# A change to a kernel

A Trainium2 kernel in raw Bass. Each change is traced through the code before it is run; then its result is given, and at the end why.

## The inputs

From the reference program:

~~~python
D_MODEL = 1024
BATCH = 1
SEQ = 128
DEPTH = 2
DEC_BATCH = 1
DEC_SEQ = 512
PAST_LEN = 128
GRID_W = 64
N_EVEN = (DEPTH + 1) // 2
N_ODD = DEPTH // 2
N_MOD = 6
RMS_EPS = 1e-6
ROPE_THETA = 10000.0
NEG_INF = -1e30
Q_BLOCK = 128
CONV_DIM = 512
CONV_W = 3
HEAD_DIM_B = 64
N_HEADS_B = 8
N_KV_B = 2
WINDOW = 128
BAND_BLOCK = 128
EVEN_IN = 3 * CONV_DIM + (N_HEADS_B + 2 * N_KV_B) * HEAD_DIM_B
EVEN_OUT = CONV_DIM + N_HEADS_B * HEAD_DIM_B
N_HEADS_C = 8
Q_LORA = 384
KV_LORA = 256
NOPE_C = 64
ROPE_C = 32
V_DIM_C = 64
MLA_SCALE = (NOPE_C + ROPE_C) ** -0.5
CHUNK = 128
N_GROUPS_D = 4
GROUP_DIM_D = 128
D_D = N_GROUPS_D * GROUP_DIM_D
ODD_IN = Q_LORA + KV_LORA + ROPE_C + 2 * D_D
ODD_OUT = N_HEADS_C * V_DIM_C + D_D
PEER_HEADS = 8
PEER_DK = 256
N_KEYS = 128
N_EXPERTS = N_KEYS * N_KEYS
PEER_TOPK = 16
PEER_BLOCK = 128
kernel_name = "hybrid_diffusion_prefix_step"
~~~

The reference program's inputs, by name, type and shape:

~~~text
x_prompt: float32 [1, 128, 1024]
x_sample: float32 [1, 512, 1024]
cache_attn_k: float32 [1, 1, 128, 2, 64]
cache_attn_v: float32 [1, 1, 128, 2, 64]
cache_mla_ckv: float32 [1, 1, 128, 256]
cache_mla_krope: float32 [1, 1, 128, 32]
c: float32 [1, 1024]
c_ctx: float32 [1024]
w_mod: float32 [2, 1024, 6144]
b_mod: float32 [2, 6144]
g_norm1: float32 [2, 1024]
g_norm2: float32 [2, 1024]
ev_w_in: float32 [1, 1024, 2304]
ev_conv_w: float32 [1, 3, 512]
ev_sink: float32 [1, 8]
ev_w_out: float32 [1, 1024, 1024]
od_w_in: float32 [1, 1024, 1696]
od_g_qnorm: float32 [1, 384]
od_w_uq: float32 [1, 384, 768]
od_g_kvnorm: float32 [1, 256]
od_w_ukv: float32 [1, 256, 1024]
od_g_sgu: float32 [1, 512]
od_w_spatial: float32 [1, 4, 128, 128]
od_b_spatial: float32 [1, 4, 128]
od_w_out: float32 [1, 1024, 1024]
peer_wq: float32 [2, 1024, 2048]
peer_subkeys: float32 [2, 8, 2, 128, 128]
peer_u: float32 [2, 16384, 1024]
peer_v: float32 [2, 16384, 1024]
g_final: float32 [1024]
~~~

## The kernel

This version passes the check below. Parts that the changes do not touch are left out, as marked.

~~~python
import concourse.bass as bass
from concourse import mybir
from contextlib import ExitStack
P = 128
D, KD = 1024, 8
NP_TOK, NL_TOK = 128, 512
T, NT = 640, 5
HALF = 320
NKEY, PICKS = 128, 128
NH = 8
EPS = 1e-6
SCALE_B, SCALE_C = 64.0 ** -0.5, 96.0 ** -0.5
SPLIT, FOUND = 8, 8
GROUP = 4
NEG = -1.0e30
def plan():
    chunks, products = [], []
    def add(layer, kind, n, made=1, size=1024, together=False):
        first = len(products)
        for i in range(n):
            if not together:
                first = len(products)
            if not together or i == n - 1:
                products.extend([(layer, kind, i, j, len(chunks)) for j in range(made)])
            chunks.append((layer, kind, i, size, first, first + made))
    add(0, "in", 18)
    add(0, "out", 8)
    add(0, "wq", 16)
    add(0, "u", 128)
    add(0, "v", 128, made=0)
    add(1, "dzv", 4, made=3, together=True)
    add(1, "in", 10)
    add(1, "ukv_v", 1, made=3)
    add(1, "head", 8, made=2, size=3 * 96 + 2 * 128)
    add(1, "out", 8)
    add(1, "wq", 16)
    add(1, "u", 128)
    add(1, "v", 128, made=0)
    return chunks, products
CHUNKS, PRODUCTS = plan()
def slots():
    slot, before, loads, had = [], [], [], {}
    start = {l: next(n for n, c in enumerate(CHUNKS) if c[:2] == (l, "u")) for l in range(2)}
    for n, chunk in enumerate(CHUNKS):
        w = (n - start[chunk[0]]) % SPLIT
        last, count = had.get(w, (None, 0))
        slot.append(w)
        before.append(last)
        loads.append(count + 1)
        had[w] = n, count + 1
    return slot, before, loads
SLOT, BEFORE, LOADS = slots()
def chunk_at(layer, kind):
    return next(n for n, c in enumerate(CHUNKS) if c[0] == layer and c[1] == kind)
def product_at(layer, kind):
    return next(n for n, c in enumerate(PRODUCTS) if c[0] == layer and c[1] == kind)
def build(nc, a):
    F, R, U32, BF = mybir.dt.float32, mybir.dt.float32r, mybir.dt.uint32, mybir.dt.bfloat16
    ALU, ACT, AX = mybir.AluOpType, mybir.ActivationFunctionType, mybir.AxisListType
    ctx = ExitStack()
    with ctx:
        slab_bytes = 212 * 1024 - 4480
        slab = ctx.enter_context(nc.sbuf_tensor("slab", [P, slab_bytes // 4], F))
        base = nc.sbuf_base - slab_bytes
        end = [base]
        def at(name, shape, off, dt=F):
            return nc.alloc_sbuf_tensor_at(name, shape, dt, offset=off)
        def sb(name, shape, dt=F):
            size = 4
            for n in shape[1:]:
                size *= n
            if dt == BF:
                size //= 2
            off = end[0]
            end[0] += (size + 31) // 32 * 32
            return at(name, shape, off, dt)
        def sem(name):
            return ctx.enter_context(nc.semaphore(name))
        SPOTS = NKEY * P * NL_TOK
        BY_DVE = 10
        FIRST_MOD = 16
        x = sb("x", [P, KD, T])
        act_at = end[0]
        a_hi = sb("a_hi", [P, KD, T], R)
        a_lo = sb("a_lo", [P, KD, T], R)
        w_hi = sb("w_hi", [P, SPLIT, 1024], R)
        w_in = sb("w_in", [P, SPLIT, 1024])
        w_lo = at("w_lo", [P, SPLIT, 1024], end[0] - SPLIT * 4096, R)
        ident = sb("ident", [P, P])
        ones = sb("ones", [P, P])
        iota = sb("iota", [P, P])
        iota_b = sb("iota_b", [P, P], BF)
        mask_at = end[0]
        mask = sb("mask", [P, 384])
        perm = sb("perm", [P, P])
        rope_at = end[0]
        rope = sb("rope", [P, 2, NL_TOK])
        mod = sb("mod", [P, 2, 48, 2])
        b_mod = sb("b_mod", [P, 2, 48])
        g_norm = sb("g_norm", [P, 5, KD])
        gain = sb("gain", [P, 4, KD, 2])
        mod_v = sb("mod_v", [P, 3, 2])
        sink = sb("sink", [P, NH])
        conv_w = sb("conv_w", [P, 4, 3])
        g_small = sb("g_small", [P, 5])
        stat = sb("stat", [P, 4, 8])
        ss = sb("ss", [P, 8])
        c_cols = sb("c_cols", [P, KD, 2])
        tok = sb("tok", [P, 1])
        tokens, asides = sb("tokens", [P, NT - 1]), sb("asides", [P, NT - 1])
        tmp_at = end[0]
        tmp = sb("tmp", [P, 2, T])
        rstd = sb("rstd", [P, T])
        picks = at("picks", [P, 3, NT, PICKS], tmp_at)
        a_out_at = end[0]
        a_out = sb("a_out", [P, 2, T])
        work = end[0]
        room = base + slab_bytes - work
        assert room >= 62464, room
        y = at("y", [P, KD, T], work)
        kT = at("kT", [P, 768], work + 20480)
        vt = at("vt", [P, 6, P], work + 23552)
        u_pad = at("u_pad", [P, 648], work + 26624)
        gate_c = at("gate_c", [P, T], work + 29216)
        conv = at("conv", [P, 642], work + 31776)
        s_sb = at("s_sb", [P, 4, 512], work + 36416)
        pt_sb = at("pt_sb", [P, 2, 512], work + 44608)
        vv = at("vv", [P, NT, 512], work + 20480)
        vt1 = at("vt1", [P, 6, 512], work + 20480)
        cq = at("cq", [P, 3, T], work + 32768)
        ckv = at("ckv", [P, 2, T], work + 40448)
        ckv_old = at("ckv_old", [P, 2, P], work + 45568)
        kr = at("kr", [32, T], work + 46592)
        kr_rope = at("kr_rope", [32, 2, NL_TOK], work + 49152)
        p_sb = at("p_sb", [P, 2, T], work + 46592)
        pt1 = at("pt1", [P, T], work + 51712)
        ws_t = at("ws_t", [P, 4, P], work)
        b_s = at("b_s", [1, 4, P], work + 2048)
        g_sgu = at("g_sgu", [P, 512], work + 4096)
        cq_hi = at("cq_hi", [P, 3, T], act_at, R)
        cq_lo = at("cq_lo", [P, 3, T], act_at + 7680, R)
        ckv_hi = at("ckv_hi", [P, 2, 768], act_at + 15360, R)
        ckv_lo = at("ckv_lo", [P, 2, 768], act_at + 21504, R)
        k_head = at("k_head", [96, 2, 768], act_at + 27648)
        q_head = at("q_head", [96, 2, T], act_at + 33792)
        c_all = at("c_all", [P, 2, D], work + 54272)
        w_mod = at("w_mod", [P, BY_DVE, D], act_at)
        w_mod0 = at("w_mod0", [P, FIRST_MOD - BY_DVE, D], work)
        w_mod_b = at("w_mod_b", [P, 2, D], work + 36416)
        w_mod_d = [at(f"w_mod_d{i}", [P, D], (work + 49152, tmp_at)[i]) for i in range(2)]
        w_mod_c = at("w_mod_c", [P, 3, D], work + 20480)
        w_mod_v = [at(f"w_mod_v{i}", [P, D], act_at + 32768 + 4096 * i) for i in range(2)]
        w_mod_u = at("w_mod_u", [P, 4, D], work + 16384)
        unread_u = at("unread_u", [P, 2, D], work + 32768)
        unread = at("unread", [P, D], a_out_at)
        scores = at("scores", [P, NT, 16, NKEY], work)
        subk = at("subk", [P, 16, NKEY], work + 40960)
        cand = at("cand", [P, NH, 16, 16], work + 40960)
        top_v = at("top_v", [P, 16, 16], work + 49152)
        top_i = at("top_i", [P, 16, 16], work + 50176, U32)
        top_f = at("top_f", [P, 16, 16], work + 51200)
        best = at("best", [P, NH, 16], work + 52224)
        place = at("place", [P, NH, 16], work + 52736, U32)
        part_i = at("part_i", [P, NH, 16], work + 53248, U32)
        part_f = at("part_f", [P, NH, 16], work + 53760)
        gate_v = at("gate_v", [P, NT - 1, PICKS], work + 8192)
        spot_i = at("spot_i", [P, NT - 1, PICKS], work + 10240, U32)
        spot, repeated = at("spot", [P, PICKS], work + 49152), at("repeated", [P, PICKS], work + 49664)
        aside, some = at("aside", [P, PICKS], work + 50176), at("some", [P, PICKS], work + 50688)
        same = at("same", [P, 16 * 112], work + 40960)
        zeros = [at(f"zeros{l}", [P, NL_TOK], work + (34368, 54272)[l]) for l in range(2)]
        ag = at("ag", [P, 4, 2, NL_TOK], work)
        p_his = at("p_his", [P, SPLIT, NL_TOK], act_at, R)
        p_los = at("p_los", [P, SPLIT, NL_TOK], act_at + 16384, R)
        found = at("found", [P, FOUND, D], work + 16384)
        total = at("total", [P, D], a_out_at)
        unread_v = at("unread_v", [P, D], tmp_at)
        where = at("where", [P, 2, PICKS], work + 45056)
        where_i = at("where_i", [P, 2, PICKS], rope_at, U32)
        pick_act = at("pick_act", [P, PICKS], rope_at + 1024)
        part_now = at("part_now", [P, 8], rope_at + 1536)
        p_out = [at("p_out0", [P, 512], mask_at), at("p_out1", [P, 512], rope_at + 2048)]
        l_out = [at(f"l_out{i}", [P, NL_TOK], a_out_at + 2048 * i) for i in range(2)]
        gate_d = [nc.dram_tensor(f"gate_d{l}", (SPOTS + NL_TOK * PICKS, 1), F, kind="Internal").ap() for l in range(2)]
        gate_rows = [t[0:SPOTS].rearrange("(c p t) o -> c p (t o)", c=NKEY, p=P) for t in gate_d]
        act_p = [nc.dram_tensor(f"act_p{l}", (NKEY * P * NP_TOK, 1), F, kind="Internal").ap() for l in range(2)]
        act_p_rows = [t.rearrange("(t e) o -> t (e o)", t=NP_TOK) for t in act_p]
        acc = [ctx.enter_context(nc.psum_tensor(f"acc{i}", [P, 2, 512], F)) for i in range(2)]
        aux = [ctx.enter_context(nc.psum_tensor(f"aux{i}", [P, 2, 512], F)) for i in range(2)]
        const_in = sem("const_in")
        const1_in, cache_in, cache1_in = sem("const1_in"), sem("cache_in"), sem("cache1_in")
        raw_in = [sem(f"raw_in{i}") for i in range(SPLIT)]
        hi_done, lo_done, slot_ready = sem("hi_done"), sem("lo_done"), sem("slot_ready")
        made = sem("made")
        taken = [sem(f"taken{i}") for i in range(2)]
        mod_in = [sem(f"mod_in{i}") for i in range(FIRST_MOD)]
        mod_b_in = [sem(f"mod_b_in{i}") for i in range(2)]
        mod_d_in = [sem(f"mod_d_in{i}") for i in range(2)]
        mod_c_in = [sem(f"mod_c_in{i}") for i in range(3)]
        x_in, ones_in, c_cols_in, c_ready = sem("x_in"), sem("ones_in"), sem("c_cols_in"), sem("c_ready")
        mod_pe_used = sem("mod_pe_used")
        mod_used, silu_ready = sem("mod_used"), sem("silu_ready")
        mod_v_in = [sem(f"mod_v_in{i}") for i in range(2)]
        mod_u_in, mod_u_used = [sem(f"mod_u_in{i}") for i in range(4)], sem("mod_u_used")
        mod_v_used, mod_v_sum, c_in = sem("mod_v_used"), sem("mod_v_sum"), sem("c_in")
        dve_step, modulated = sem("dve_step"), sem("modulated")
        sq_ready, sq_used = sem("sq_ready"), sem("sq_used")
        var_ready, rstd_ready = sem("var_ready"), sem("rstd_ready")
        h_ready, hi_ready, lo_ready = sem("h_ready"), sem("hi_ready"), sem("lo_ready")
        rope_done, rope_applied = sem("rope_done"), sem("rope_applied")
        s_done, s_read = sem("s_done"), sem("s_read")
        neg_ready, e_ready, p_ready = sem("neg_ready"), sem("e_ready"), sem("p_ready")
        pt_done, pt_ready, pv_done, pv_read = sem("pt_done"), sem("pt_ready"), sem("pv_done"), sem("pv_read")
        state_out = sem("state_out")
        mix_done, mix_read, vv_ready = sem("mix_done"), sem("mix_read"), sem("vv_ready")
        conv_ready, ss_ready, ss_inv, ss_root = sem("conv_ready"), sem("ss_ready"), sem("ss_inv"), sem("ss_root")
        lat_norm, lat_hi, lat_lo, kr_ready = sem("lat_norm"), sem("lat_hi"), sem("lat_lo"), sem("kr_ready")
        sc_done, sc_read = sem("sc_done"), sem("sc_read")
        subk_in = sem("subk_in")
        shifted, exp_done, picks_ready = sem("shifted"), sem("exp_done"), sem("picks_ready")
        zero_ready, zero_out = sem("zero_ready"), [sem(f"zero_out{l}") for l in range(2)]
        spots_ready, spots_out = sem("spots_ready"), [sem(f"spots_out{t}") for t in range(NT - 1)]
        a_st = [sem(f"a_stored{i}") for i in range(2)]
        ag_in = [sem(f"ag_in{i}") for i in range(4)]
        p_made, p_hi, p_lo = sem("p_made"), sem("p_hi"), sem("p_lo")
        v_done, v_taken, v_sum = sem("v_done"), sem("v_taken"), sem("v_sum")
        hi_v, lo_v, where_ready = sem("hi_v"), sem("lo_v"), sem("where_ready")
        found_in = [sem(f"found_in{i}") for i in range(FOUND)]
        act_in = [sem(f"act_in{i}") for i in range(2)]
        made_p, taken_p = sem("made_p"), sem("taken_p")
        p_st = [sem(f"p_stored{i}") for i in range(2)]
        part_ready, added, total_turned = sem("part_ready"), sem("added"), sem("total_turned")
        y_ready, y_out = sem("y_ready"), sem("y_out")
        block = ctx.enter_context(nc.Block())
        N_CONST, N_CONST1 = 10, 5
        MODS_U = 16
        MODS_AT = 14 * SPLIT
        MODS_LATE = 8
        MODS_B, MODS_D, MODS_C = range(16, 26), range(26, 32), range(32, 40)
        B_BESIDE, D_BESIDE = range(1, 6), (8, 9, 11, 12, 14, 16)
        C_BESIDE = {25: (0, 5), 26: (5, 6), 27: (6, 7), 28: (7, 8)}
        D_AT = (4, 10, 12, 19, 21, 28)
        LATE = SPLIT
        SPLIT_BOTH = NKEY - LATE + NKEY
        ROUTED = (1, 2, 3, 4, 0)
        EXP_AT = (12, 32, 56, 80, 104)
        ZEROS = 16
        OUT = {l: product_at(l, "out") for l in range(2)}
        WQ = {l: product_at(l, "wq") for l in range(2)}
        UM = {l: product_at(l, "u") for l in range(2)}
        IN = {l: product_at(l, "in") for l in range(2)}
        DZV = product_at(1, "dzv")
        UKV, HEAD = product_at(1, "ukv_v"), product_at(1, "head")
        UC = {l: chunk_at(l, "u") for l in range(2)}
        VC = {l: chunk_at(l, "v") for l in range(2)}
        A_ALL = (NKEY // 2, NKEY // 2)
        BODIES = NKEY // SPLIT
        NUNIT = NT * NH
        OCTETS = PICKS // 8
        FOURS = NKEY // GROUP
        V_BANKS = [(b, h) for b in ("aux1", "aux0", "acc0", "acc1") for h in range(2)]
        ADDS = [("latent", k) for k in range(4)] + [("prompt", k) for k in range(4)] + \
               [(side, k) for k in range(4, KD) for side in ("latent", "prompt")]
        SQ = [0, 8, 16, 24, 27, 29, 37]
        CONV_FIRST, CONV_EVERY = 2, 3
        MIXED_AT = [34, 35, 36, 37, 38, 39, 40]
        UNITS0 = [(j, s, b) for j in range(4) for s in range(2) for b in range(NT)]
        def local(b):
            lo, hi = max(1, b - 1), min(4, b + 1)
            return lo + 1, hi - lo + 1
        def key_tiles(b):
            return [1] if b == 0 else [0] + [local(b)[0] + c for c in range(local(b)[1])]
        def s_bank(u):
            return aux[0][:, u % 2, :]
        def conv_done(v):
            c = CONV_FIRST + v // CONV_EVERY
            return c if v >= 0 and v % CONV_EVERY == CONV_EVERY - 1 and c < 12 else None
        def keys_of(b):
            return P if b == 0 else P + local(b)[1] * P
        def halves(t):
            return t.rearrange("p (h t) -> p h t", h=2)
        def wait(eng, s, value):
            if not isinstance(value, int) or value > 0:
                eng.wait_ge(s, value)
        def has_taken(eng, m):
            eng.wait_ge(taken[m % 2], m // 2 + 1)
        def split_by_pool(n):
            return n + 1 - SPLIT_BOTH * CHUNKS[n][0]
        def input_by_both(l, c):
            return SPLIT_BOTH * l + c - LATE + 1
        def value_by_both(l, c):
            return SPLIT_BOTH * l + NKEY - LATE + c + 1
        def last_use(n):
            layer, kind, i, size, first, past = CHUNKS[n]
            if kind == "v":
                return v_done, NKEY * layer + i + 1
            if kind == "u":
                return made_p, NKEY // GROUP * layer + i // GROUP + 1
            return made, past
        def v_bank(dt):
            name, h = V_BANKS[dt]
            return {"aux1": aux[1], "aux0": aux[0], "acc0": acc[0], "acc1": acc[1]}[name][:, h, :]
        def landing(slot, size=1024):
            return w_in[:, slot, 0:size]
        def source(n):
            layer, kind, i, size = CHUNKS[n][:4]
            if kind in ("u", "v"):
                return a[kind][layer, i]
            if kind == "wq":
                return a["wq"][layer, i]
            if kind == "head":
                return a["head"][i]
            if kind == "dzv":
                return a["in1"][i]
            if kind == "in" and layer == 1:
                return a["in1"][4 + i]
            if kind == "ukv_v":
                return a["ukv_v"]
            return a[f"{kind}{layer}"][i]
        @block.sync
        def _(sp):
            def load_chunk(n):
                if BEFORE[n] is not None:
                    sp.wait_ge(*last_use(BEFORE[n]))
                sp.dma_start(landing(SLOT[n], CHUNKS[n][3]), source(n)).then_inc(raw_in[SLOT[n]], 16)
            for n in range(2):
                load_chunk(n)
            for n in range(BY_DVE):
                if n < FIRST_MOD - BY_DVE:
                    sp.dma_start(w_mod0[:, n], a["w_mod0"][n]).then_inc(mod_in[BY_DVE + n], 16)
                sp.dma_start(w_mod[:, n], a["w_mod"][0, n]).then_inc(mod_in[n], 16)
            def used(tile):
                return tile + 1 - (FIRST_MOD - BY_DVE)
            for l in range(2):
                for n in range(0 if l else 1, len(CHUNKS)):
                    if CHUNKS[n][0] == l and CHUNKS[n][1] not in ("u", "v"):
                        if n >= 2:
                            load_chunk(n)
                        if l == 0 and n in B_BESIDE:
                            for k in MODS_B[2 * (n - 1):2 * n]:
                                if n > 1:
                                    sp.wait_ge(mod_used, used(k - 2))
                                sp.dma_start(w_mod_b[:, k % 2], a["w_mod"][0, k]).then_inc(mod_b_in[k % 2], 16)
                        if l == 0 and n in D_BESIDE:
                            i = D_BESIDE.index(n)
                            if i == 0:
                                sp.wait_ge(lo_ready, KD)
                            if i >= 2:
                                sp.wait_ge(mod_used, used(MODS_D[i - 2]))
                            sp.dma_start(w_mod_d[i % 2][:], a["w_mod"][0, MODS_D[i]]).then_inc(mod_d_in[i % 2], 16)
                        if l == 0 and n in C_BESIDE:
                            for i in range(*C_BESIDE[n]):
                                if i == 0:
                                    sp.wait_ge(pv_done, NUNIT)
                                    sp.wait_ge(conv_ready, 4)
                                    sp.wait_ge(state_out, 32)
                                if i >= 3:
                                    sp.wait_ge(mod_used, used(MODS_C[i - 3]))
                                sp.dma_start(w_mod_c[:, i % 3], a["w_mod"][0, MODS_C[i]]).then_inc(mod_c_in[i % 3], 16)
                def load_inputs(i, u):
                    if isinstance(i, int) and i == 0:
                        sp.wait_ge(*last_use(BEFORE[UC[l] + u]))
                    else:
                        sp.wait_ge(made_p, FOURS * l + u // GROUP - 1 + 2 * i)
                    sp.dma_start(landing(u), a["u"][l, bass.ds(u + SPLIT * i, 1)].rearrange("o p n -> (o p) n"))\
                      .then_inc(raw_in[u], 16)
                def load_modulation(t):
                    if t >= 4:
                        sp.wait_ge(mod_u_used, t - 3)
                    rows = a["w_mod"][0, 40 + t] if t < MODS_LATE else a["w_mod"][1, t - MODS_LATE]
                    sp.dma_start(w_mod_u[:, t % 4, :], rows).then_inc(mod_u_in[t % 4], 16)
                for u in range(SPLIT):
                    load_inputs(0, u)
                with sp.Fori(1, MODS_AT // SPLIT if l == 0 else BODIES) as i:
                    for u in range(SPLIT):
                        load_inputs(i, u)
                if l == 0:
                    sp.wait_ge(shifted, NT)
                    for t in range(4):
                        load_modulation(t)
                    for c in range(MODS_AT, NKEY):
                        load_inputs(c // SPLIT, c % SPLIT)
                        load_modulation(c - MODS_AT + 4)
                    for t in range(NKEY - MODS_AT + 4, MODS_LATE + MODS_U):
                        load_modulation(t)
                def load_values(c, u):
                    slot = u
                    sp.dma_start(landing(slot), a["v"][l, bass.ds(c, 1)].rearrange("o p n -> (o p) n"))\
                      .then_inc(raw_in[slot], 16)
                def load_ag(c, u):
                    if not (isinstance(c, int) and c < 4):
                        sp.wait_ge(p_lo, NKEY * l + c - 3)
                    for w, rows in enumerate((a["act_s"][l, bass.ds(c, 1), :, P:T], gate_rows[l][bass.ds(c, 1)])):
                        sp.dma_start(ag[:, u % 4, w], rows.rearrange("o p n -> (o p) n")).then_inc(ag_in[u % 4], 16)
                for u in range(GROUP):
                    sp.wait_ge(*last_use(BEFORE[VC[l] + u]))
                    load_values(u, u)
                for t in range(NT - 1):
                    sp.wait_ge(spots_out[t], 16 * PICKS * (l + 1))
                for s in range(2):
                    sp.wait_ge(a_st[s], 16 * (A_ALL[s] * l + SPLIT // 2))
                for u in range(GROUP):
                    load_ag(u, u)
                for u in range(GROUP, SPLIT):
                    sp.wait_ge(*last_use(BEFORE[VC[l] + u]))
                    load_values(u, u)
                for s in range(2):
                    sp.wait_ge(a_st[s], 16 * A_ALL[s] * (l + 1))
                if l == 0:
                    for u in range(2):
                        sp.dma_start(w_mod_v[u][:], a["w_mod"][1, MODS_U + u]).then_inc(mod_v_in[u], 16)
                for u in range(GROUP, SPLIT):
                    load_ag(u, u)
                with sp.Fori(1, BODIES) as i:
                    for u in range(SPLIT):
                        load_ag(u + SPLIT * i, u)
                        sp.wait_ge(v_done, NKEY * l - SPLIT + u + 1 + SPLIT * i)
                        load_values(u + SPLIT * i, u)
                        if l == 0 and u in (0, 4):
                            sp.wait_ge(mod_v_used, 2 * i + u // 4 - 1)
                            sp.dma_start(w_mod_v[u // 4][:], a["w_mod"][1, bass.ds(MODS_U + u // 4 + 2 * i, 1)]
                                         .rearrange("o p n -> (o p) n")).then_inc(mod_v_in[u // 4], 16)
            for k in range(KD):
                sp.wait_ge(y_ready, k + 1)
                sp.dma_start(a["y"][:, k, :], y[:, k, :]).then_inc(y_out, 16)
            sp.wait_ge(y_out, 16 * KD)
            sp.wait_ge(state_out, 16 * 4)
        @block.gpsimd
        def _(pool):
            def low(count, slot, size):
                pool.wait_ge(hi_done, count)
                pool.tensor_tensor(w_lo[:, slot, 0:size], landing(slot, size),
                                   w_hi[:, slot, 0:size].bitcast(F), ALU.subtract).then_inc(lo_done, 1)
            def split_chunk(n):
                slot, size = SLOT[n], CHUNKS[n][3]
                pool.wait_ge(raw_in[slot], 16 * LOADS[n])
                pool.tensor_copy(w_hi[:, slot, 0:size], landing(slot, size)).then_inc(hi_done, 1)
                low(split_by_pool(n), slot, size)
            def split_loop(l):
                first = UC[l]
                with pool.Fori(0, LATE // SPLIT) as i:
                    for u in range(SPLIT):
                        n = first + u
                        pool.wait_ge(raw_in[u], 16 * LOADS[n] + 16 * i)
                        pool.sem_inc(slot_ready, 1)
                        pool.tensor_copy(w_hi[:, u, :], landing(u)).then_inc(hi_done, 1)
                        low(split_by_pool(n) + SPLIT * i, u, 1024)
            rows_of_v = a["v"].rearrange("l c p n -> (l c p) n")
            def fetch_row(l, k):
                if PICKS * l + k >= FOUND:
                    pool.wait_ge(added, PICKS * l + k - FOUND + 1)
                pool.indirect_dma_start(found[:, k % FOUND, :], None, rows_of_v,
                                        bass.IndirectOffsetOnAxis(ap=where_i[:, 0, k:k + 1], axis=0))\
                    .then_inc(found_in[k % FOUND], 16)
            def fetch_act(l, k):
                pool.indirect_dma_start(pick_act[:, k:k + 1], None, act_p[l],
                                        bass.IndirectOffsetOnAxis(ap=where_i[:, 1, k:k + 1], axis=0))\
                    .then_inc(act_in[k // 4 % 2], 16)
            def values_of(l):
                pool.wait_ge(where_ready, l + 1)
                for t in range(NT - 1):
                    pool.wait_ge(spots_out[t], 16 * PICKS * (l + 1))
                for k in range(FOUND):
                    fetch_row(l, k)
                for k in range(2):
                    pool.wait_ge(p_st[k], 16 * FOURS // 2 * (l + 1))
                for k in range(PICKS):
                    if k % 4 == 0 and k >= 8:
                        pool.wait_ge(part_ready, 2 * OCTETS * l + k // 4 - 1)
                    if k % 4 == 0:
                        for j in range(k, k + 4):
                            fetch_act(l, j)
                    if k >= FOUND:
                        fetch_row(l, k)
            def scatter_gates(l):
                pool.wait_ge(zero_out[l], 16 * ZEROS)
                for n in range(NT - 1):
                    pool.wait_ge(spots_ready, (NT - 1) * l + n + 1)
                    for k in range(PICKS):
                        pool.indirect_dma_start(gate_d[l], bass.IndirectOffsetOnAxis(ap=spot_i[:, n, k:k + 1], axis=0),
                                                gate_v[:, n, k:k + 1], None).then_inc(spots_out[n], 16)
            pool.memset(zeros[0][:], 0.0).then_inc(zero_ready, 1)
            for l in range(2):
                if l:
                    pool.wait_ge(mod_v_used, 48 - MODS_U)
                    pool.memset(zeros[1][:], 0.0).then_inc(zero_ready, 1)
                for n in range(len(CHUNKS)):
                    if CHUNKS[n][0] == l and CHUNKS[n][1] not in ("u", "v"):
                        if n == 2:
                            pool.wait_ge(lo_ready, KD)
                        split_chunk(n)
                split_loop(l)
                scatter_gates(l)
                values_of(l)
        @block.tensor
        def _(pe):
            def begin(m):
                pe.wait_ge(lo_done, split_by_pool(PRODUCTS[m][4]))
                if m >= 2:
                    pe.wait_ge(taken[m % 2], m // 2)
                return acc[m % 2], SLOT[PRODUCTS[m][4]]
            def linear_step(out, w, width, k, kt, hi, lo, n, off=0):
                wh = w_hi[:, w, off + k * width:off + (k + 1) * width]
                wl = w_lo[:, w, off + k * width:off + (k + 1) * width]
                pe.matmul(out, wh, hi[:, k, n], start=(k == 0), stop=False)
                pe.matmul(out, wh, lo[:, k, n], start=False, stop=False)
                return pe.matmul(out, wl, hi[:, k, n], start=False, stop=(k == kt - 1))
            def linear(out, w, width, kt, hi, lo, n, off=0):
                for k in range(kt):
                    mm = linear_step(out, w, width, k, kt, hi, lo, n, off)
                return mm
            def by_feature(m, width=P, kt=KD, hi=a_hi, lo=a_lo, cols=HALF, off=0):
                bank, w = begin(m)
                for h in range(2):
                    mm = linear(bank[0:width, h, 0:cols], w, width, kt, hi, lo,
                                slice(h * cols, (h + 1) * cols), off)
                mm.then_inc(made, 1)
            def conv_steps():
                for m in range(IN[0] + 6 + CONV_FIRST, IN[0] + 18):
                    bank, w = begin(m)
                    for h in range(2):
                        for k in range(KD):
                            mm = linear_step(bank[:, h, 0:HALF], w, P, k, KD, a_hi, a_lo,
                                             slice(h * HALF, (h + 1) * HALF))
                            if h == 1 and k == KD - 1:
                                mm.then_inc(made, 1)
                            yield
            def by_feature_pair(m, ready):
                pair = [begin(m), begin(m + 1)]
                for k in range(KD):
                    pe.wait_ge(lo_ready, ready + k + 1)
                    for bank, w in pair:
                        for h in range(2):
                            mm = linear_step(bank[:, h, 0:HALF], w, P, k, KD, a_hi, a_lo,
                                             slice(h * HALF, (h + 1) * HALF))
                        if k == KD - 1:
                            mm.then_inc(made, 1)
            def by_token(m, tiles, width, kt=KD, hi=a_hi, lo=a_lo, weights=None, ready=None):
                bank, w = begin(m)
                flat = bank[:].rearrange("p a n -> p (a n)")
                weights = weights or (lambda t, k: t[:, w, k * width:(k + 1) * width])
                order = [(j, k) for j in range(len(tiles)) for k in range(kt)]
                if ready is not None:
                    order.sort(key=lambda jk: jk[1])
                for j, k in order:
                    if ready is not None and j == 0:
                        pe.wait_ge(lo_ready, ready + k + 1)
                    n = slice(tiles[j] * P, tiles[j] * P + P)
                    out = flat[:, j * width:(j + 1) * width]
                    pe.matmul(out, hi[:, k, n], weights(w_hi, k), start=(k == 0), stop=False)
                    pe.matmul(out, lo[:, k, n], weights(w_hi, k), start=False, stop=False)
                    mm = pe.matmul(out, hi[:, k, n], weights(w_lo, k), start=False, stop=(k == kt - 1))
                mm.then_inc(made, 1)
            norms = [0]
            def norm_sum(k, tiles=KD):
                i = norms[0]
                if k == 0 and i:
                    pe.wait_ge(var_ready, i)
                q = SQ[i] + k
                pe.wait_ge(sq_ready, q + 1)
                for h in range(2):
                    mm = pe.matmul(aux[0][:, h, 0:HALF], ones[:], tmp[:, q % 2, h * HALF:(h + 1) * HALF],
                                   start=(k == 0), stop=(k == tiles - 1), skip_group_check=True)
                mm.then_inc(sq_used, 1)
                if k == tiles - 1:
                    norms[0] += 1
            def norm_sums(tiles=KD):
                for k in range(tiles):
                    norm_sum(k, tiles)
            def rope_turn(i, m, src, rows=P):
                has_taken(pe, m)
                if i >= 2:
                    pe.wait_ge(rope_applied, i - 1)
                pe.matmul(aux[1][0:rows, i % 2, :], perm[0:rows, 0:rows], src, start=True, stop=True)\
                  .then_inc(rope_done, 1)
            def scores_of(u):
                j, s, b = UNITS0[u]
                rows = slice(64 * s, 64 * s + 64)
                if u >= 2:
                    pe.wait_ge(s_read, u - 1)
                q = y[rows, 4 + j, b * P:(b + 1) * P]
                bank = s_bank(u)
                if b == 0:
                    pe.matmul(bank[:, 0:P], q, kT[rows, P:2 * P], start=True, stop=True).then_inc(s_done, 1)
                else:
                    lo, n = local(b)
                    pe.matmul(bank[:, 0:P], q, kT[rows, 0:P], start=True, stop=True)
                    pe.matmul(bank[:, P:P + n * P], q, kT[rows, lo * P:(lo + n) * P], start=True, stop=True)\
                      .then_inc(s_done, 1)
            pe.wait_ge(ones_in, 16)
            pe.wait_ge(c_ready, 1)
            def modulate_columns(tile):
                pe.wait_ge(mod_in[BY_DVE + tile], 16)
                for kt in range(KD):
                    mm = pe.matmul(aux[1][:, 0, 2 * tile:2 * tile + 2], w_mod0[:, tile, kt * P:(kt + 1) * P],
                                   c_cols[:, kt, :], start=(kt == 0), stop=(kt == KD - 1))
                mm.then_inc(mod_pe_used, 1)
            for tile in range(3):
                modulate_columns(tile)
            norm_sums()
            for tile in range(3, FIRST_MOD - BY_DVE):
                modulate_columns(tile)
            by_feature_pair(IN[0], 0)
            for m in range(IN[0] + 2, IN[0] + 6):
                if m == IN[0] + 5:
                    by_token(m, range(NT), P)
                else:
                    by_feature(m)
            for i in range(5):
                rope_turn(i, IN[0] + i, y[:, 4 + i, NP_TOK:T] if i < 4 else kT[:, 2 * P:6 * P])
            for m in range(IN[0] + 6, IN[0] + 6 + CONV_FIRST):
# ... lines 612 to 674 left out
                def latent_steps(m0, w, taken_value, split, split_value):
                    pe.wait_ge(split, split_value)
                    pe.wait_ge(taken[m0 % 2], taken_value)
                    for k in range(KD):
                        mm = linear_step(acc[0][:, m0 % 2, :], w, P, k, KD, a_hi, a_lo, slice(P, T))
                        if k == KD - 1:
                            mm.then_inc(made, 1)
                        yield
# ... lines 683 to 704 left out
                def by_pool(c):
                    return split_by_pool(UC[l] + c)
                def by_both(c):
                    return input_by_both(l, c)
                def early(i):
                    for c in (0, GROUP):
                        four_chunks(c, i, SPLIT, lo_done, by_pool)
                def late(i):
                    for c in (LATE, LATE + GROUP):
                        four_chunks(c, i, SPLIT, lo_v, by_both)
# ... lines 715 to 719 left out
                def value_step(dt, u, start, stop):
                    w = u
                    wh, wl = w_hi[:, w, dt * P:(dt + 1) * P], w_lo[:, w, dt * P:(dt + 1) * P]
                    pe.matmul(v_bank(dt), wh, p_his[:, u, :], start=start, stop=False)
                    pe.matmul(v_bank(dt), wh, p_los[:, u, :], start=False, stop=False)
                    return pe.matmul(v_bank(dt), wl, p_his[:, u, :], start=False, stop=stop)
                def chunk_ready(i, u):
                    pe.wait_ge(p_lo, NKEY * l + u + 1 + SPLIT * i)
                    pe.wait_ge(lo_v, value_by_both(l, u) + SPLIT * i)
# ... lines 729 to 813 left out
            def head_turn(h):
                has_taken(pe, HEAD + 2 * h)
                pe.matmul(acc[1][0:96, 0, :], perm[0:96, 0:96], q_head[:, h % 2, NP_TOK:T],
                          start=True, stop=True).then_inc(rope_done, 1)
# ... lines 818 to 880 left out
            def squares(src, tiles=KD, complete=None):
                for k in range(tiles):
                    q = SQ[norm[0]] + k
                    if complete:
                        complete(k)
                    if q >= 2:
                        act.wait_ge(sq_used, q - 1)
                    act.activation(tmp[:, q % 2, :], src[:, k, :], ACT.Square).then_inc(sq_ready, 1)
            def root():
                act.wait_ge(var_ready, norm[0] + 1)
                act.activation(rstd[:], rstd[:], ACT.Sqrt).then_inc(rstd_ready, 1)
                norm[0] += 1
# ... lines 893 to 902 left out
            def take(m, out, in_, func=ACT.Copy):
                act.wait_ge(made, m + 1)
                act.activation(out, in_, func).then_inc(taken[m % 2], 1)
            def feature(m, width=P, cols=HALF):
                return acc[m % 2][0:width, :, 0:cols]
# ... lines 908 to 925 left out
            def take_conv(c):
                m, j = IN[0] + 6 + c, c // 3
                if c % 3 == 0:
                    take(m, halves(y[:, j, :]), feature(m))
                elif c % 3 == 1:
                    if j:
                        has_taken(act, m - 2)
                    take(m, halves(gate_c[:]), feature(m))
            for c in range(CONV_FIRST):
                take_conv(c)
            def store_zeros(l, n):
                if n == 0:
                    act.wait_ge(zero_ready, l + 1)
                keys = slice(NKEY // ZEROS * n, NKEY // ZEROS * (n + 1))
                act.dma_start(gate_rows[l][keys].rearrange("e p t -> p e t"),
                              zeros[l][:].unsqueeze(1).to_broadcast([P, NKEY // ZEROS, NL_TOK]))\
                   .then_inc(zero_out[l], 16)
# ... lines 943 to 997 left out
                def activation(slot, m0, made_value, stores, taken_value, c):
                    out = l_out[slot]
                    act.wait_ge(made, made_value)
                    wait(act, a_st[slot], 16 * stores)
                    act.activation(out[:], acc[0][:, m0 % 2, :], ACT.Gelu_apprx_tanh).then_inc(taken[m0 % 2], 1)
                    act.wait_ge(taken[m0 % 2], taken_value)
                    act.dma_start(a["act_s"][l, bass.ds(c, 1), :, P:T].rearrange("o p n -> (o p) n"), out[:])\
                       .then_inc(a_st[slot], 16)
                def prompt(g, k):
                    act.wait_ge(made_p, FOURS * l + g + 1)
                    if not (isinstance(g, int) and g < 2 and l == 0):
                        act.wait_ge(p_st[k], 16 * (FOURS // 2) * l + 8 * (g - k))
                    act.activation(p_out[k][:], acc[1][:, k, :], ACT.Gelu_apprx_tanh).then_inc(taken_p, 1)
                    act.wait_ge(taken_p, FOURS * l + g + 1)
                    act.dma_start(act_p_rows[l][:, bass.ds(4 * P * g, 4 * P)], p_out[k][:]).then_inc(p_st[k], 16)
                def high_u(c, i):
                    act.wait_ge(raw_in[c % SPLIT], 16 * LOADS[UC[l] + c % SPLIT] + 16 * (c // SPLIT) + 16 * i)
                    act.activation(w_hi[:, c % SPLIT, :], landing(c % SPLIT), ACT.Copy).then_inc(hi_v, 1)
# ... lines 1016 to 1027 left out
                def exponentials(n):
                    act.wait_ge(shifted, NT * l + n + 1)
                    gate_in = picks[:, 2, ROUTED[n], :]
                    act.activation(gate_in, gate_in, ACT.Exp).then_inc(exp_done, 1)
                def bodies(first, past):
                    with act.Fori(0, past - first) as i:
                        for g in (2 * first, 2 * first + 1):
                            group(g, i, True)
# ... lines 1036 to 1042 left out
                def high_v(i, u):
                    slot = u
                    act.wait_ge(raw_in[slot], 16 * LOADS[VC[l] + u] + 16 * i)
                    act.activation(w_hi[:, slot, :], landing(slot), ACT.Copy).then_inc(hi_v, 1)
                def high_p(i, u):
                    n = NKEY * l + u + SPLIT * i
                    act.wait_ge(p_made, n + 1)
                    if isinstance(i, int) and i == 0:
                        act.wait_ge(made_p, FOURS * (l + 1))
                    else:
                        act.wait_ge(v_done, n - SPLIT + 1)
                    act.activation(p_his[:, u, :], ag[:, u % 4, 0, :], ACT.Copy).then_inc(p_hi, 1)
# ... lines 1055 to 1073 left out
            def x_complete(l):
                return lambda k: act.wait_ge(v_taken, 16 * l + ADDS.index(("prompt", k)) + 1)
# ... lines 1076 to 1107 left out
            def take_gating(c):
                m = IN[1] + 6 + c
                take(m, halves(y[:, 4 + c, :]), feature(m), ACT.Gelu_apprx_tanh)
# ... lines 1111 to 1139 left out
            def take_head(h, which):
                m = HEAD + 2 * h + which
                act.wait_ge(made, m + 1)
                out, rows, cols = ((q_head[:, h % 2, :], 96, HALF), (k_head[0:64, h % 2, :], 64, 384))[which]
                act.activation(halves(out), acc[1][0:rows, :, 0:cols], ACT.Copy).then_inc(taken[m % 2], 1)
# ... lines 1145 to 1174 left out
        def _(dve):
            steps = [0]
            def note(ins):
                ins.then_inc(dve_step, 1)
                steps[0] += 1
            def settle():
                dve.wait_ge(dve_step, steps[0])
            def step(ins):
                note(ins)
                settle()
            norm = [0]
            def variance(tiles=KD):
                dve.wait_ge(sq_used, SQ[norm[0]] + tiles)
                step(dve.tensor_scalar(halves(rstd[:]), aux[0][:, :, 0:HALF], 1.0 / (P * tiles), EPS,
                                       ALU.mult, ALU.add))
                dve.reciprocal(rstd[:], rstd[:]).then_inc(var_ready, 1)
                norm[0] += 1
                dve.wait_ge(rstd_ready, norm[0])
# ... lines 1193 to 1212 left out
            def rotate(i, src, bank, cos_sin, mult_rows=P):
                t = rstd[0:mult_rows, 0:NL_TOK]
                dve.wait_ge(rope_done, i + 1)
                note(dve.tensor_tensor(t, bank, cos_sin[:, 1, :], ALU.mult))
                step(dve.tensor_tensor(src, src, cos_sin[:, 0, :], ALU.mult))
                dve.tensor_tensor(src, src, t, ALU.add).then_inc(rope_applied, 1)
                dve.wait_ge(rope_applied, i + 1)
            def modulate(w, out):
                for c in range(2):
                    ins = dve.tensor_tensor_reduce(out=unread[:], in0=w, in1=c_all[:, c, :],
                                                   scale=1.0, scalar=0.0, op0=ALU.mult, op1=ALU.add,
                                                   accum_out=out[:, c:c + 1])
                    if c == 0:
                        step(ins)
                ins.then_inc(mod_used, 1)
            def add_bias(l, first=0, past=48):
                step(dve.tensor_tensor(mod[:, l, first:past], mod[:, l, first:past],
                                       b_mod[:, l, first:past].unsqueeze(2).to_broadcast([P, past - first, 2]),
                                       ALU.add))
            dve.wait_ge(silu_ready, 1)
            for k in range(BY_DVE):
                dve.wait_ge(mod_in[k], 16)
                modulate(w_mod[:, k, :], mod[:, 0, k, :])
                dve.wait_ge(mod_used, k + 1)
                if k == BY_DVE - 3:
# ... lines 1238 to 1243 left out
            def gains(n):
                row = (1, 4)[n % 2]
                step(dve.scalar_tensor_tensor(gain[:, n], mod[:, n // 2, KD * row:KD * row + KD, :], 1.0,
                                              g_norm[:, n, :].unsqueeze(2).to_broadcast([P, KD, 2]),
                                              ALU.add, ALU.mult))
# ... lines 1249 to 1258 left out
            def modulate_next(tile, w, into, count):
                dve.wait_ge(into, 16 * count)
                modulate(w, mod[:, 0, tile, :])
                dve.wait_ge(mod_used, tile + 1 - (FIRST_MOD - BY_DVE))
# ... lines 1263 to 1278 left out
            def conv_sum(j):
                step(dve.tensor_scalar(conv[:], u_pad[:, 0:642], conv_w[:, j, 0:1], None, ALU.mult))
                for w in (1, 2):
                    step(dve.scalar_tensor_tensor(conv[:], u_pad[:, w:w + 642], conv_w[:, j, w:w + 1], conv[:],
                                                  ALU.mult, ALU.add))
            def conv_out(j):
                has_taken(dve, IN[0] + 6 + 3 * j)
                note(dve.tensor_tensor(y[:, j, 0:P], y[:, j, 0:P], conv[:, 0:P], ALU.mult))
                dve.tensor_tensor(y[:, j, P:T], y[:, j, P:T], conv[:, 130:642], ALU.mult).then_inc(conv_ready, 1)
            def low_part(k, s):
                dve.wait_ge(hi_ready, KD * s + k + 1)
                dve.tensor_tensor(a_lo[:, k, :], y[:, k, :], a_hi[:, k, :].bitcast(F), ALU.subtract)\
                   .then_inc(lo_ready, 1)
# ... lines 1292 to 1330 left out
                def modulate_c(i):
                    modulate_next(MODS_C[i], w_mod_c[:, i % 3, :], mod_c_in[i % 3], i // 3 + 1)
# ... lines 1333 to 1372 left out
            def low_u(l, c):
                dve.wait_ge(hi_v, input_by_both(l, c))
                dve.tensor_tensor(w_lo[:, c % SPLIT, :], landing(c % SPLIT), w_hi[:, c % SPLIT, :].bitcast(F),
                                  ALU.subtract).then_inc(lo_v, 1)
            def route(l):
                four = [P, NH, 16, 16]
                lows, spent = [LATE], [-35.0]
                def lows_to(past):
                    while lows[0] < past:
                        low_u(l, lows[0])
                        lows[0] += 1
                def spend(us):
                    spent[0] += us
                    while spent[0] > 5.3:
                        spent[0] -= 5.3
                        lows_to(min(lows[0] + 1, NKEY))
                def route_tile(t):
                    def data(h):
                        return scores[:, t, h, :]
# ... lines 1392 to 1472 left out
                if l == 0:
                    for t in range(NKEY - MODS_AT, MODS_LATE + MODS_U):
                        modulate_u(t)
                    dve.wait_ge(mod_u_used, MODS_LATE + MODS_U)
                    add_bias(0, 40, 48)
                step(dve.scalar_tensor_tensor(where[:, 0, :], picks[:, 1, 0, :], float(P), picks[:, 0, 0, :],
                                              ALU.mult, ALU.add))
                step(dve.tensor_scalar(where[:, 1, :], where[:, 0, :], tok[:, 0:1], None, ALU.add))
                if l:
                    step(dve.tensor_scalar(where[:, 0, :], where[:, 0, :], float(NKEY * P), None, ALU.add))
                dve.tensor_copy(where_i[:], where[:]).then_inc(where_ready, 1)
            def experts(l):
                def form(i, k):
                    n = NKEY * l + k + SPLIT * i
                    dve.wait_ge(ag_in[k % 4], 32 * (32 * l + k // 4 + 1) + 64 * i)
                    dve.tensor_tensor(ag[:, k % 4, 0, :], ag[:, k % 4, 0, :], ag[:, k % 4, 1, :], ALU.mult)\
                       .then_inc(p_made, 1)
                def low_p(i, k):
                    n = NKEY * l + k + SPLIT * i
                    dve.wait_ge(p_hi, n + 1)
                    dve.tensor_tensor(p_los[:, k, :], ag[:, k % 4, 0, :], p_his[:, k, :].bitcast(F), ALU.subtract)\
                       .then_inc(p_lo, 1)
                def modulate_v(i, s):
                    dve.wait_ge(mod_v_in[s], 16 + 16 * i)
                    for c in range(2):
                        wait(dve, mod_v_sum, 2 * s + c + 4 * i)
                        dve.tensor_tensor_reduce(out=unread_v[:], in0=w_mod_v[s][:], in1=c_all[:, c, :], scale=1.0,
                                                 scalar=0.0, op0=ALU.mult, op1=ALU.add,
                                                 accum_out=mod_v[:, s, c:c + 1]).then_inc(mod_v_sum, 1)
                    dve.wait_ge(mod_v_sum, 2 * s + 2 + 4 * i)
                    dve.tensor_copy(mod[:, 1, bass.ds(MODS_U + s + 2 * i, 1), :], mod_v[:, s:s + 1, :])\
                       .then_inc(mod_v_used, 1)
                def low_v(i, u):
                    slot = u
                    dve.wait_ge(hi_v, value_by_both(l, u) + SPLIT * i)
                    dve.tensor_tensor(w_lo[:, slot, :], landing(slot), w_hi[:, slot, :].bitcast(F),
                                      ALU.subtract).then_inc(lo_v, 1)
                def parts(q, half):
                    dve.wait_ge(act_in[half], 64 * (OCTETS * l + 1) + 64 * q)
                    cols = slice(4 * half, 4 * half + 4)
                    dve.tensor_tensor(part_now[:, cols], pick_act[:, bass.ds(8 * q + 4 * half, 4)],
                                      picks[:, 2, 0, bass.ds(8 * q + 4 * half, 4)], ALU.mult)\
                       .then_inc(part_ready, 1)
                    dve.wait_ge(part_ready, 2 * OCTETS * l + half + 1 + 2 * q)
# ... lines 1517 to 1542 left out
                def body(i):
                    for u in range(SPLIT):
                        half = (u // 4 + 1) % 2
                        chunk(i, u, i - 1 if half else i, half)
# ... lines 1547 to 1570 left out
                if l == 0:
                    dve.wait_ge(mod_v_used, 48 - MODS_U)
            out_and_route(0)
            route(0)
# ... lines 1575 to 1619 left out
            def turn_head(h):
                rotate(6 + h, q_head[:, h % 2, NP_TOK:T], acc[1][0:96, 0, :], rope[0:96], 96)
# ... lines 1622 to 1645 left out
def constants():
    import numpy as np
    f = np.float32
    out = {"ident": np.eye(P, dtype=f), "ones": np.ones((P, P), f),
           "iota": np.tile(np.arange(NKEY, dtype=f), (P, 1))}
    q, k = np.arange(P)[:, None], np.arange(3 * P)[None, :]
    out["mask"] = np.where(np.abs(k - P - q) <= P, 0.0, NEG).astype(f)
    def tables(dr):
        n = dr // 4
        freqs = np.power(f(10000.0), -np.arange(n, dtype=f) / f(n)).astype(f)
        t = np.arange(NL_TOK)
        row, col = (t // 64).astype(f), (t % 64).astype(f)
        ang = np.concatenate([row[:, None] * freqs, col[:, None] * freqs], axis=1).astype(f)
        cos, sin = np.cos(ang).astype(f).T, np.sin(ang).astype(f).T
        return np.concatenate([cos, cos]), np.concatenate([-sin, sin])
    def swap(dr):
        return np.roll(np.eye(dr, dtype=f), dr // 2, axis=0)
    cos, sin = tables(64)
    out["rope0"] = np.stack([np.tile(cos, (2, 1)), np.tile(sin, (2, 1))], axis=1)
# ... lines 1665 to 1674 left out
def layout(i):
    import numpy as np
    def chunks(w, n=None):
        k, m = w.shape[0] // P, w.shape[1] // P
        return w.reshape(k, P, m, P).transpose(2, 1, 0, 3).reshape(m, P, k * P)
    def columns(v):
        return v.reshape(-1, P).T
    def features(t):
        return t.T.reshape(t.shape[1] // P, P, t.shape[0]).transpose(1, 0, 2)
    o = {}
    o["x"] = features(np.concatenate([i["x_prompt"][0], i["x_sample"][0]]))
    o["c_all"] = np.broadcast_to(np.stack([i["c_ctx"], i["c"][0]]), (P, 2, D))
    o["w_mod"] = i["w_mod"].transpose(0, 2, 1).reshape(2, 48, P, D)
    o["w_mod0"] = chunks(i["w_mod"][0][:, 10 * P:16 * P])
    o["c_cols"] = np.stack([columns(i["c_ctx"]), columns(i["c"][0])], axis=2)
    o["b_mod"] = i["b_mod"].reshape(2, 48, P).transpose(2, 0, 1)
# ... lines 1691 to 1723 left out
_OUTS = {"y": (P, KD, T), "new_k": (P, P), "new_v": (P, P), "new_ckv": (P, 2, P), "new_kr": (32, P)}
def kernel(**inputs):
# ... lines 1726 to 1734 left out
    for name, v in data.items():
        v = _np.ascontiguousarray(v)
        arrays[f"in_{name}"] = v
        args[name] = nc.dram_tensor(f"in_{name}", v.shape, _mybir.dt.from_np(v.dtype), kind="ExternalInput").ap()
    for name, shape in _OUTS.items():
        args[name] = nc.dram_tensor(f"out_{name}", shape, f32, kind="ExternalOutput").ap()
    for name in ("act_s", "gate_s"):
        args[name] = nc.dram_tensor(name, (2, NKEY, P, T), f32, kind="Internal").ap()
# ... lines 1743 to 1751 left out
~~~

## The check

Each version is built for the chip and then run in the instruction-level simulator with its race detector on. The run must end, and the outputs must be finite and agree with the reference within bounds. A version can fail by a data race, a semaphore race, a deadlock, NaN or inf, wrong values, a read of memory that it has not written, or a refusal by the build. The simulator fills memory that was never written with NaN and refuses most reads of bytes that still belong to an earlier tile.

## Change 1, to the kernel above

~~~diff
--- before.py
+++ after.py
@@ -149,7 +149,7 @@
         w_mod_b = at("w_mod_b", [P, 2, D], work + 36416)
         w_mod_d = [at(f"w_mod_d{i}", [P, D], (work + 49152, tmp_at)[i]) for i in range(2)]
         w_mod_c = at("w_mod_c", [P, 3, D], work + 20480)
-        w_mod_v = [at(f"w_mod_v{i}", [P, D], act_at + 32768 + 4096 * i) for i in range(2)]
+        w_mod_v = [at(f"w_mod_v{i}", [P, D], (work + 49152, act_at + 36864)[i]) for i in range(2)]
         w_mod_u = at("w_mod_u", [P, 4, D], work + 16384)
         unread_u = at("unread_u", [P, 2, D], work + 32768)
         unread = at("unread", [P, D], a_out_at)
@@ -392,6 +392,9 @@
                         sp.wait_ge(p_lo, NKEY * l + c - 3)
                     for w, rows in enumerate((a["act_s"][l, bass.ds(c, 1), :, P:T], gate_rows[l][bass.ds(c, 1)])):
                         sp.dma_start(ag[:, u % 4, w], rows.rearrange("o p n -> (o p) n")).then_inc(ag_in[u % 4], 16)
+                if l == 0:
+                    sp.wait_ge(where_ready, 1)
+                    sp.dma_start(w_mod_v[0][:], a["w_mod"][1, MODS_U]).then_inc(mod_v_in[0], 16)
                 for u in range(GROUP):
                     sp.wait_ge(*last_use(BEFORE[VC[l] + u]))
                     load_values(u, u)
@@ -407,8 +410,7 @@
                 for s in range(2):
                     sp.wait_ge(a_st[s], 16 * A_ALL[s] * (l + 1))
                 if l == 0:
-                    for u in range(2):
-                        sp.dma_start(w_mod_v[u][:], a["w_mod"][1, MODS_U + u]).then_inc(mod_v_in[u], 16)
+                    sp.dma_start(w_mod_v[1][:], a["w_mod"][1, MODS_U + 1]).then_inc(mod_v_in[1], 16)
                 for u in range(GROUP, SPLIT):
                     load_ag(u, u)
                 with sp.Fori(1, BODIES) as i:
~~~

### Trace

1. The hunks.
 - `w_mod_v`: buffer 0 moves from `act_at + 32768` to `work + 49152`. Buffer 1 stays at `act_at + 36864`. Shape `[P, D]` and F32 are unchanged.
 - Sync queue, l == 0, before the first value loads: a new `sp.wait_ge(where_ready, 1)`, then the load of tile `MODS_U` into buffer 0, incrementing `mod_v_in[0]`.
 - Sync queue, after the full `a_st` wait: the two-buffer loop becomes one load into buffer 1, incrementing `mod_v_in[1]`.

2. Bytes of the new place. A row is 1024 * 4 = 4096 bytes, so buffer 0 covers work+49152 to work+53248. It is inside the slab, because `room >= 62464`.
 - Names ending at its lower edge: `found` is 16384 + 8 * 4096 = 49152; `subk` and `cand` are 40960 + 8192 = 49152; `kr` is 46592 + 2560 = 49152. `where` (45056 to 46080) and `same` (ends 48128) lie below it.
 - Names beginning above it: `part_i` at 53248, `part_f` at 53760, `c_all` and `zeros[1]` at 54272.
 - Names inside it: `top_v`, `top_i`, `top_f`, `best`, `place`, `spot`, `repeated`, `aside`, `some`; the earlier `w_mod_d[0]`; and layer 1's `kr_rope` (49152 to 53248), `p_sb` (46592 to 51712) and part of `pt1` (from 51712).

3. Can routing still touch those bytes when the load lands? The increment comes from `dve.tensor_copy(where_i[:], where[:]).then_inc(where_ready, 1)`, the last printed line of `route`. The tiles are routed before `where` is formed, and two `step` calls just ahead of the copy wait for every noted Vector instruction. The gate scatter reads `spot_i` at work+10240 and `gate_v` at work+8192, not `spot`. ScalarE's `exponentials` work on `picks`, at `tmp_at`. The inner lines of `route_tile` are left out, but they run before this increment. The old `w_mod_d[0]` readers have passed too: Vector waits on `mod_used` after each of them, well before routing. The new wait covers this reuse.

4. Can the new wait deadlock? Sync now stops before value chunks 0 to 3. Reaching `where_ready` needs `modulate_u(t)` up to 23, `low_u` up to chunk 127, and the exponentials.
 - Modulation tiles 0 to 23 are all issued earlier on sync: 0 to 3, then 4 to 19 beside chunks 112 to 127, then 20 to 23.
 - All 128 input chunks are also issued earlier.
 - The last exponential is placed by `EXP_AT` at 104, within the input chunks.
 - `low_v` belongs to `experts`, which is defined apart from `route`.

 No printed line of the route needs a value load, an `ag` load or `mod_v_in`. Parts of `group`, `high` and `route` are left out. On the printed lines the wait is met.

5. Semaphore counts. `where_ready` rises once per layer, both times from Vector, so threshold 1 is met only by layer 0's copy; the second increment follows layer 0's experts. For `mod_v_in[0]`, the new load gives 16 and `modulate_v(0, 0)` waits for 16. In the sync loop at i=1, u=0, `mod_v_used >= 1` is waited for before tile 18 is loaded, giving 32, which `modulate_v(1, 0)` needs. At i=8 the wait is 15 and the tile is 32; at i=15 it is 29 and tile 46. Buffer 1 at i=15 waits for 30 and loads tile 47. Each buffer has its own semaphore and at most one load in flight, as the Trainium skill's DMA page asks. No load is lost or doubled.

6. Does buffer 1 keep its guard? It lies in `a_lo`'s tail, and its load still follows both full `a_st` waits. Those stores follow Gelu reads that wait on the latent products. `p_los` ends at act_at + 32768. Buffer 0 no longer needs that guard.

7. Is buffer 0 disturbed over the 16 expert bodies? `ag` ends at work+16384, `found` at 49152, `pick_act` and `part_now` are in the rope area, `total` is at `a_out_at`, and `unread_v` is at `tmp_at`. None reaches it.

8. Could `kr_rope` be loaded during layer 0's experts? It has exactly the same bytes, and its load and guard are among the left-out lines. The printed experts end with `dve.wait_ge(mod_v_used, 48 - MODS_U)`, so Vector work of layer 1 comes after all buffer 0 reads. Whether the constant load is tied to that wait stays unseen; `p_sb` and `pt1` are layer 1 results and come later. This leaves a residual doubt, not a finding.

9. Operand legality: a row of `a["w_mod"]` to a contiguous SBUF tile is the same DMA form as the loop's other loads, and `tensor_tensor_reduce` still reads SBUF in both inputs from partition 0.

10. Forecast: no printed fault. The riskiest access is the early write over the routing scratch, closed by `sp.wait_ge(where_ready, 1)`; its later lifetime against `kr_rope` is the remaining risk. A pass is expected.

Verdict before the run: it passes the check (chance of passing: 77 in 100).

### Result

The version passed the check.

## Why change 1 passed

A near version failed with a data race:

~~~text
RaceCondition: Single-core race (core 0)
WRITE(found_140) without proper synchronization with prior op WRITE(w_mod_v0_113) that updates mod_v_in0 to 16, but this WRITE only waited on mod_v_in0 >= 0. Both are SDMA packets (numbered per (queue, engine) ring, over the whole run, in the order their producers registered them): prior is packets on HWDGE queue of SP (qSPDynamicHW) engines 0,1,2,3,4,5,6,7,8,9,10,11,12,13,14,15 (#234 on engine 0); current is packets on SWDGE queue 0 (qPoolDynamic) engines 0,1,2,3,4,5,6,7,8,9,10,11,12,13,14,15 (#519 on engine 0): different DMA queues, and nothing but a waited semaphore orders packets across qu [cut]
[cut]
~~~

From that version to this one:

~~~diff
--- before.py
+++ after.py
@@ -150,5 +150,5 @@
         w_mod_d = [at(f"w_mod_d{i}", [P, D], (work + 49152, tmp_at)[i]) for i in range(2)]
         w_mod_c = at("w_mod_c", [P, 3, D], work + 20480)
-        w_mod_v = [at(f"w_mod_v{i}", [P, D], work + 46080 + 4096 * i) for i in range(2)]
+        w_mod_v = [at(f"w_mod_v{i}", [P, D], (work + 49152, act_at + 36864)[i]) for i in range(2)]
         w_mod_u = at("w_mod_u", [P, 4, D], work + 16384)
         unread_u = at("unread_u", [P, 2, D], work + 32768)
@@ -395,6 +395,5 @@
                 if l == 0:
                     sp.wait_ge(where_ready, 1)
-                    for u in range(2):
-                        sp.dma_start(w_mod_v[u][:], a["w_mod"][1, MODS_U + u]).then_inc(mod_v_in[u], 16)
+                    sp.dma_start(w_mod_v[0][:], a["w_mod"][1, MODS_U]).then_inc(mod_v_in[0], 16)
                 for u in range(GROUP):
                     sp.wait_ge(*last_use(BEFORE[VC[l] + u]))
@@ -411,4 +410,6 @@
                 for s in range(2):
                     sp.wait_ge(a_st[s], 16 * A_ALL[s] * (l + 1))
+                if l == 0:
+                    sp.dma_start(w_mod_v[1][:], a["w_mod"][1, MODS_U + 1]).then_inc(mod_v_in[1], 16)
                 for u in range(GROUP, SPLIT):
                     load_ag(u, u)
~~~

The easiest break is an overlap with `found`. Buffer 0's early load waits only for `where_ready`, and after that Pool's `fetch_row` also fills `found`, `at("found", [P, FOUND, D], work + 16384)`. That tile ends at work+49152 (16384 + 8 * 4096). The line `(work + 49152, act_at + 36864)[i]` starts buffer 0 exactly there, ending at 53248, so the two writers share no byte. The routing scratch under it is finished before `where_ready` rises, and buffer 1 keeps its old place behind both full `a_st` waits.

The near version put buffer 0 at `work + 46080`. Its bytes 46080 to 49152 lay inside `found` slot 7 (45056 to 49152). Both loads waited for `where_ready` (Pool's also for `spots_out`), and neither waited for the other. The message names that pair, `found_140` against `w_mod_v0_113`, on the SP and Pool queues; the slot is not printed, but slot 7 is the only one that buffer 0 overlaps. The rule is in the message: only a waited semaphore orders packets across queues. The Trainium skill's DMA page agrees that nothing else orders these two DMAs, on different queues. The kernel before the change had buffer 0 at `act_at + 32768`, away from `found`.

On a chip. No chip run of this version is shown, and a pass in the simulator leaves that open.

The trace in hindsight. The forecast was right. Step 2 decided it: it adds `found` to 16384 + 8 * 4096 = 49152, the first byte of buffer 0, and step 7 repeats that `found` does not reach it over the bodies. Step 3 closes the routing scratch by `where_ready`. Step 10 named the routing scratch as riskiest; the near run shows `found` was the neighbour that broke. Steps 3 and 4 rested partly on left-out routing lines, and step 8 left `kr_rope` open; the passing run settles these for the simulator.

To carry over. When a DMA buffer is moved so its load can start earlier, add up in bytes every tile that other queues fill after the same semaphore. A wait that both writers share does not order them, so their ranges must be disjoint or one must be ordered after the other's completion, for example by waiting for the other's semaphore, itself or through an engine that has waited for it.
